# A change to a kernel

A Trainium2 kernel in raw Bass. Each change is traced through the code before it is run; then its result is given, and at the end why.

## The inputs

From the reference program:

~~~python
D_MODEL = 1024
BATCH = 1
SEQ = 512
DEPTH = 1
DEC_BATCH = 8
DEC_SEQ = 4
PAST_LEN = 256
PAGE_SIZE = 128
A_HEADS = 4
A_DQK = 128
A_DV = 256
A_CHUNK = 64
B_HEADS = 16
B_KV = 4
B_REP = B_HEADS // B_KV
B_HD = 64
CMP_BLOCK = 64
SEL_BLOCK = 64
N_SEL = 16
WINDOW = 512
SEL_QBLOCK = 64
WIN_QBLOCK = 128
P_HEADS = 8
P_NKEYS = 128
P_EXPERTS = P_NKEYS * P_NKEYS
P_DKEY = 256
P_DHALF = P_DKEY // 2
P_TOPK = 16
P_TBLOCK = 256
DN_ALPHA = (2.0 * DEPTH) ** 0.25
DN_BETA = (8.0 * DEPTH) ** -0.25
LN_EPS = 1e-5
NEG = -1e30
SPLIT_SIZES = (A_HEADS * A_DQK, A_HEADS * A_DQK, A_HEADS * A_DV, A_HEADS, A_HEADS, A_HEADS * A_DV,
               B_HEADS * B_HD, 2 * B_KV * B_HD, 2 * B_KV * B_HD, 2 * B_KV * B_HD, 3 * B_HEADS)
D_IN = sum(SPLIT_SIZES)
kernel_name = "hybrid_mlstm_nsa_peer_step"
~~~

The reference program's inputs, by name, type and shape:

~~~text
x_prompt: float32 [1, 512, 1024]
x_sample: float32 [8, 4, 1024]
cache_cmp_kv: float32 [20, 128, 2, 4, 64]
cache_slc_kv: float32 [20, 128, 2, 4, 64]
cache_win_kv: float32 [8, 256, 2, 4, 64]
state_C: float32 [8, 4, 128, 256]
state_n: float32 [8, 4, 128]
state_m: float32 [8, 4]
page_table: int32 [8, 2]
w_in: float32 [1024, 5688]
b_in: float32 [5688]
norm_a_g: float32 [1024]
nsa_pe: float32 [2, 64, 64]
nsa_w_cmp: float32 [2, 64, 64, 64]
w_br_a: float32 [1024, 1024]
w_br_b: float32 [1024, 1024]
w_merge: float32 [1024, 2048]
w_out: float32 [1024, 1024]
ln1_g: float32 [1024]
ln1_b: float32 [1024]
peer_wq: float32 [1024, 2048]
peer_keys: float32 [8, 2, 128, 128]
peer_u: float32 [16384, 1024]
peer_v: float32 [16384, 1024]
ln2_g: float32 [1024]
ln2_b: float32 [1024]
~~~

## The kernel

This version passes the check below. Parts that the changes do not touch are left out, as marked.

~~~python
from contextlib import ExitStack
import numpy as np
import concourse.bass as bass
from concourse import mybir
ALU = mybir.AluOpType
ACT = mybir.ActivationFunctionType
AX = mybir.AxisListType
F32 = mybir.dt.float32
F32R = mybir.dt.float32r
I32 = mybir.dt.int32
U32 = mybir.dt.uint32
P = 128
D = 1024
DC = D // P
TP = 512
# ... lines 16 to 24 left out
AH, DQK, DV = 4, 128, 256
BH, KV, REP, HD = 16, 4, 4, 64
# ... lines 27 to 31 left out
SLOPES = [2.0 ** (-8.0 * (h + 1) / BH) for h in range(BH)]
# ... lines 33 to 38 left out
    def add(self, k=1):
# ... lines 40 to 43 left out
class Semaphores:
    def __init__(self, nc):
        self.nc, self.made = nc, []
    def __call__(self, name):
        self.made.append(self.nc.alloc_semaphore(name))
# ... lines 49 to 53 left out
    def at(name, off, shape, dt=F32):
        return nc.alloc_sbuf_tensor_at(name, shape, dt, offset=SB0 + 4 * off)
    s = Names()
    s.at = at
# ... lines 58 to 65 left out
    s.bqT = at("bqT", 5632, [P, BH // 2, T])
# ... lines 67 to 90 left out
def stage_project(nc, s, io):
    at = s.at
# ... lines 93 to 98 left out
    cbias = at("col_bias", w0 + 7744, [P, 40])
# ... lines 100 to 121 left out
    sem = Semaphores(nc)
    with ExitStack() as ctx:
# ... lines 124 to 147 left out
        def _(sp):
# ... lines 149 to 155 left out
            sp.dma_start(cbias[:, :], io.b_cols).then_inc(b_in, 16)
# ... lines 157 to 163 left out
        def _(pe):
# ... lines 165 to 226 left out
            for k, (name, i) in enumerate(TILES):
# ... lines 228 to 236 left out
        def _(dve):
            dve.memset(s.vn[:, :, :, DV:DV + 1], 1.0).then_inc(ones_set, 1)
            dve.memset(s.ifn[:, :, :], 0.0).then_inc(ones_set, 1)
            def low(g):
                dve.wait_ge(wh_done, g + 1)
                dve.tensor_tensor(w_lo[:, g % 3, :], w_raw[:, g % 3, :], w_hi[:, g % 2, :].bitcast(F32),
                                  ALU.subtract).then_inc(wl_done, 1)
            low(0)
            for dc in range(DC):
                dve.wait_ge(xh_done, dc + 1)
# ... lines 247 to 253 stand in the diff
                for g in range(group_at[k] + 1, min(g1 + 1, NGROUPS)):
                    low(g)
                u = unit_at[k]
                if name == "v" or name == "sv":
                    b = row_no[name, i]
                    for t in range(NT):
                        rows = ROWS[t]
# ... lines 261 to 271 left out
                bcol = cbias[:, tile_at[k]:tile_at[k] + 1]
                for half in range(2):
# ... lines 274 to 288 left out
                    else:
                        dst = {"q": s.qT, "k": s.kT, "bq": s.bqT}[name]
                        dve.tensor_scalar(dst[:, i, toks], src, bcol, scale[name], ALU.add, ALU.mult).then_inc(dve_done, 1)
# ... lines 292 to 306 left out
        def _(act):
            def high(g):
# ... lines 309 to 311 left out
                act.copy(w_hi[:, g % 2, :], w_raw[:, g % 3, :]).then_inc(wh_done, 1)
            def turned_gates():
# ... lines 314 to 316 left out
                act.copy(s.ifn[:, 0:4, :], src[:, :, 0:8])
                act.copy(s.ifn[0:TS, 4, :], tr[0:TS, 1, 4 * NIG:4 * NIG + 8])
                act.copy(s.gat[:, 0:4, :], src[:, :, 8:NIG])
                act.copy(s.gat[0:TS, 4, :], tr[0:TS, 1, 4 * NIG + 8:5 * NIG]).then_inc(turn_done, 1)
            def turned_keys(t):
                r = ROWS[t]
                act.wait_ge(turn_psum, t + 2)
                act.copy(s.kn[0:r, t, :], tr[0:r, t % 2, :]).then_inc(turn_done, 1)
            high(0)
            for dc in range(DC):
                act.wait_ge(x_in[dc], 16)
                act.copy(s.xTh[:, dc, :], x_raw[:, dc, :]).then_inc(xh_done, 1)
            for k, (name, i) in enumerate(TILES):
# ... lines 330 to 335 left out
                if name in ACT_TILES:
# ... lines 337 to 342 left out
                    for half in range(2):
# ... lines 344 to 346 left out
                        if name == "o":
                            act.activation(s.oT[:, i, t0:t0 + nt], src, ACT.Sigmoid, bias=bcol).then_inc(act_done, 1)
                        else:
                            act.activation(stage[:, i % 2, t0:t0 + nt], src, ACT.Identity, bias=bcol).then_inc(act_done, 1)
# ... lines 351 to 355 left out
            def link(ins):
                ins.then_inc(const_step, 1)
                pool.wait_ge(const_step, step.add())
# ... lines 359 to 411 left out
def stage_mlstm(nc, s, io):
    at, r4 = s.at, s.free
# ... lines 414 to 458 left out
    sem = Semaphores(nc)
    with ExitStack() as ctx:
# ... lines 461 to 469 left out
        v.dist_ready = sem("dist_ready")
# ... lines 471 to 473 left out
        v.scores = sem("scores")
# ... lines 475 to 499 left out
        ps = ctx.enter_context(nc.psum_tensor("ps_m", [P, 8, 512], F32))
# ... lines 501 to 511 left out
        def _(pool):
# ... lines 513 to 517 left out
            for h in range(AH):
                pool.wait_ge(v.pc_ready, h + 1)
                pool.dma_start(io.p_C[0, h].rearrange("p (a b) -> p a b", a=4), s.kn[:, 0:4, h * DQK:h * DQK + 64]).then_inc(v.c_out, 16)
# ... lines 521 to 530 left out
        def _(pe):
# ... lines 532 to 559 left out
            for h in range(AH):
# ... lines 561 to 571 left out
                pe.matmul(ps[0:TS, 4, 384:384 + TS], s.kT[:, h, TP:T], s.qT[:, h, TP:T], start=True, stop=True)\
                  .then_inc(v.scores, 1)
# ... lines 574 to 606 left out
            pe.transpose(ps[0:AH, 4, 0:DQK], pn[:, :], s.ident[:, :]).then_inc(v.n_turned, 1)
# ... lines 608 to 619 left out
        def _(dve):
            step = Count()
            def link(ins):
                ins.then_inc(v.chain, 1)
                dve.wait_ge(v.chain, step.add())
# ... lines 625 to 630 left out
            dve.tensor_tensor(lf[:, :, :], t2[:, :, :], lf[:, :, :], ALU.subtract).then_inc(v.lf_ready, 1)
# ... lines 632 to 663 left out
            dve.tensor_tensor(abr[:, :], m0[:, :], ms[:, :, DS - 1], ALU.subtract).then_inc(v.m_ready, 1)
# ... lines 665 to 669 left out
            for h in range(AH):
# ... lines 671 to 674 left out
                for i in range(4):
                    dve.tensor_scalar(ew[:, offs[i]:offs[i] + widths[i]], ps[:, 0, i * P:TP], an[:, i, h:h + 1], 0.0,
                                      ALU.subtract, ALU.max).then_inc(v.dist_ready, 1)
                dve.tensor_scalar(ews[:, :], ps[0:TS, 1, 0:TS], an[0:TS, 4, h:h + 1], 0.0, ALU.subtract, ALU.max)\
                   .then_inc(v.dist_ready, 1)
                link(dve.tensor_copy(mT[:, :], ps[:, 0, TP - 1:TP]))
                dve.tensor_scalar(wt[:, :], an[:, 0:4, h], mT[:, 0:1], None, ALU.subtract).then_inc(v.wt_in, 1)
# ... lines 682 to 693 left out
                dve.wait_ge(v.scores, h + 1)
# ... lines 695 to 754 left out
            dve.tensor_copy(pnrow[:, :], ps[0:AH, 4, 0:DQK]).then_inc(v.n_copied, 1)
# ... lines 756 to 762 left out
        def _(act):
            act.wait_ge(v.gate_ready, 1)
            act.activation(t1[:, :, :], t1[:, :, :], ACT.Exp, scale=-1.0).then_inc(v.act_chain, 1)
            act.wait_ge(v.act_chain, 1)
            act.activation(lf[:, :, :], t1[:, :, :], ACT.Ln, bias=1.0).then_inc(v.act_chain, 1)
# ... lines 768 to 772 left out
            act.activation(wsi[:, 0, :], wsl[:, :], ACT.Exp).then_inc(v.cols_read, 1)
            for h in range(AH):
                for i in range(5):
                    act.wait_ge(v.dist_ready, 5 * h + i + 1)
                    x = ew[:, offs[i]:offs[i] + widths[i]] if i < 4 else ews[:, :]
                    act.activation(x, x, ACT.Exp, scale=-1.0).then_inc(v.weight_ready, 1)
                act.wait_ge(v.wt_in, h + 1)
                act.activation(wt[:, :], wt[:, :], ACT.Exp).then_inc(v.wt_ready, 1)
# ... lines 781 to 785 left out
    at = s.at
    s.ybT = at("ybT", 25728, [P, DC, T])
    s.kcP = at("kcP", 30080, [P, KV, 8])
    s.kcS = at("kcS", 30112, [HD, DB, KV, 4])
    s.vbd = at("vbd", 30240, [P, BH, HD])
    s.vcn = at("vcn", 31264, [8, 4, KV, HD])
    s.hm = at("hm", 32288, [P, BH])
    s.gden = at("gden", 32304, [P, NT, 48])
    s.att = 36992
def stage_compress(nc, s, io):
    place_attention(s)
    at, a0 = s.at, s.att
# ... lines 798 to 807 left out
    sem = Semaphores(nc)
    with ExitStack() as ctx:
# ... lines 810 to 813 left out
        ps = ctx.enter_context(nc.psum_tensor("ps_c", [P, 8, 512], F32))
# ... lines 815 to 827 left out
        def _(pool):
            pool.affine_select(out=s.hm[:, :], in_=s.ones[:, 0:BH], compare_op=ALU.is_ge, fill=0.0, base=0,
                               pattern=[[-8, BH]], channel_multiplier=1).then_inc(masks, 1)
            pool.wait_ge(masks, 1)
            pool.affine_select(out=s.hm[:, :], in_=s.hm[:, :], compare_op=ALU.is_ge, fill=0.0, base=7,
                               pattern=[[8, BH]], channel_multiplier=-1)
            for h in range(BH):
                last = pool.memset(slope_row[:, h:h + 1], -SLOPES[h])
# ... lines 836 to 859 left out
        def _(dve):
            step = Count()
            def link(ins):
                ins.then_inc(chain, 1)
                dve.wait_ge(chain, step.add())
# ... lines 865 to 873 left out
            for r in range(REP):
# ... lines 875 to 885 left out
            link(dve.tensor_copy(s.vbd[:, 0, :], ps[:, 7, 0:HD]))
            for h in range(BH - 1, -1, -1):
                dve.tensor_scalar(s.vbd[:, h, :], s.vbd[:, 0, :], s.hm[:, h:h + 1], None, ALU.mult)
            last = None
            for q in range(2):
                last = dve.tensor_copy(s.vcn[:, 2 * q:2 * q + 2, :, :].rearrange("k j g e -> k (j g e)"), ps[0:8, 4 + q, :])
            last.then_inc(v_read, 1)
    sem.clear()
def half_of(x, h):
# ... lines 895 to 918 stand in the diff
        made, dist_ready, chain = sem("dist_made"), sem("dist_ready2"), sem("att_chain")
# ... lines 920 to 927 stand in the diff
        @block.gpsimd
        def _(pool):
            pool.iota(dist[:, :], pattern=[[-1, TP]], base=384, channel_multiplier=1,
                      allow_small_or_imprecise_dtypes=True)
            pool.iota(cdist[:, :, :], pattern=[[P, 4], [-CB, 8]], base=1 - CB, channel_multiplier=1,
                      allow_small_or_imprecise_dtypes=True).then_inc(made, 1)
            pool.wait_ge(made, 1)
            pool.affine_select(out=dist[:, :], in_=dist[:, :], compare_op=ALU.is_ge, fill=BIG, base=384,
                               pattern=[[-1, TP]], channel_multiplier=1)
            pool.affine_select(out=valid[:, :, :], in_=s.ones[:, 0:32].rearrange("p (i n) -> p i n", i=4),
                               compare_op=ALU.is_ge, fill=0.0, base=1 - CB, pattern=[[P, 4], [-CB, 8]],
# ... lines 939 to 984 stand in the diff
            scores(1)
            pe.wait_ge(pc_ready, 1)
            for i in range(4):
                last = pe.transpose(ps[:, 7, i * P:(i + 1) * P], pc[:, i, :, :].rearrange("p h n -> p (h n)"),
                                    s.ident[:, :])
            last.then_inc(pcT_psum, 1)
            for u in range(NU):
                if u + 2 < NU:
                    scores(u + 2)
                turn(u)
                if u >= 1:
                    output(u - 1)
            output(NU - 1)
        @block.vector
        def _(dve):
            step = Count()
            def link(ins):
                ins.then_inc(chain, 1)
                dve.wait_ge(chain, step.add())
            dve.wait_ge(gate_exp, 1)
            dve.tensor_scalar(s.gden[:, 0:4, :], s.gden[:, 0:4, :], 1.0, None, ALU.add)
            link(dve.tensor_scalar(s.gden[0:TS, 4, :], s.gden[0:TS, 4, :], 1.0, None, ALU.add))
            dve.wait_ge(dist_ready, 1)
            for i in range(4):
                last = dve.tensor_tensor(cb[:, i, :, :], cdist[:, i, :].unsqueeze(1).broadcast_to([P, BH, 8]),
                                         s.slope_row[:, :].unsqueeze(2).broadcast_to([P, BH, 8]), ALU.mult)
            link(last)
            def flat(x):
                return x[:, :, :, :].rearrange("p i h n -> p (i h) n")
# ... lines 1014 to 1020 stand in the diff
            dve.tensor_tensor(flat(pc), flat(pc), cmf.unsqueeze(2).broadcast_to([P, 64, 8]), ALU.subtract)\
               .then_inc(cexp_in, 1)
            dve.wait_ge(cexp_done, 1)
            link(dve.tensor_reduce(cmf, flat(pc), AX.X, ALU.add))
            link(dve.tensor_tensor(cm[:, :, :], cm[:, :, :], s.gden[:, 0:4, 0:BH], ALU.mult))
            link(dve.reciprocal(cmf, cmf))
            link(dve.tensor_tensor(flat(pc), flat(pc), cmf.unsqueeze(2).broadcast_to([P, 64, 8]), ALU.mult))
            for i in range(4):
# ... lines 1029 to 1101 stand in the diff
    at, a0, f0 = s.at, s.att, 30240
    W = 2 * PAST + TS
    qs = at("qs", a0, [HD, 4, BH, 8])
    rows = at("kv_rows", a0 + 512, [P, 2, 2, 4, 2 * KV * HD])
    kt = at("kt_s", a0 + 8704, [HD, 2, 2, KV, PAST])
    ex = at("ex_s", a0 + 12800, [P, 2, W])
    pt = at("pt_s", a0 + 13888, [P, 2, 4 * P])
    ptn = at("ptn", a0 + 14912, [TS, 2, P])
    pcs = at("pcs", a0 + 15168, [P, 8])
    pctT = at("pcsT", a0 + 15176, [8, P])
    bias = at("bias_s", a0 + 15304, [P, W])
    newd = at("newd", a0 + 15848, [P, 4, TS])
    gd = at("gd", a0 + 15976, [P, 4, 4])
    tmp = at("gtmp", a0 + 15992, [P, 3, BH])
    cbias = at("cbias_s", a0 + 16040, [P, 8])
    cols = at("cols_s", a0 + 16048, [P, 16])
    icol = at("icol", a0 + 16064, [P, 8], I32)
    mx = at("mx_s", a0 + 16072, [P, 8])
    table = at("table_s", a0 + 16080, [1, DB * NPG], I32)
    nv = at("nv", a0 + 16096, [P, 4])
    sel = at("sel", f0, [TS, 4, BH, 8])
    v1 = at("nv1", f0 + 512, [P, 4, TS])
    v2 = at("nv2", f0 + 640, [P, 4, TS])
    keysT = [s.kslT, s.kwiT]
    vals = [s.vsl, s.vwi]
    slope, t4, b2, nb2, t8 = (cols[:, i:i + 1] for i in range(5))
    sem = Semaphores(nc)
    with ExitStack() as ctx:
# ... lines 1130 to 1133 left out
        c_psum, s_psum, s_max, s_exp, s_scaled = sem("sc_psum"), sem("ss_psum"), sem("ss_max"), sem("ss_exp"), sem("ss_scaled")
        t_psum, t_dve, t_act, o_psum, o_done = sem("st_psum"), sem("st_dve"), sem("st_act"), sem("so_psum"), sem("so_done")
        ps = ctx.enter_context(nc.psum_tensor("ps_s", [P, 8 * 512], F32))
        block = ctx.enter_context(nc.Block())
        @block.sync
        def _(sp):
            sp.dma_start(table[:, :], io.page_table.rearrange("b n -> (b n)").unsqueeze(0)).then_inc(table_in, 16)
            sp.wait_ge(table_in, 16)
            for j in range(4):
                if j >= 2:
                    sp.wait_ge(o_psum, j - 1)
# ... lines 1145 to 1152 left out
        def _(pool):
            pool.iota(icol[:, 0:1], pattern=[[0, 1]], base=0, channel_multiplier=1)
            pool.iota(bias[:, 0:512], pattern=[[0, 2], [-1, PAST]], base=PAST, channel_multiplier=0,
# ... lines 1156 to 1158 left out
            pool.iota(cbias[:, :], pattern=[[0, 2], [-CB, 4]], base=PAST - CB + 1, channel_multiplier=0,
# ... lines 1160 to 1162 left out
            pool.affine_select(out=sel[:, :, :, :], in_=sel[:, :, :, :], compare_op=ALU.is_equal, fill=0.0, base=0,
                               pattern=[[-8, 4], [0, BH], [-1, 8]], channel_multiplier=1).then_inc(sel_ready, 1)
        @block.tensor
        def _(pe):
            pe.wait_ge(sel_ready, 2)
            for j in range(4):
                last = pe.matmul(ps[:, 6 * 512 + 48 * j:6 * 512 + 48 * (j + 1)],
                                 sel[:, j, :, :].rearrange("w h t -> w (h t)"), s.gden[0:TS, 4, :], start=True, stop=True)
            last.then_inc(gd_psum, 1)
            for j in range(4):
# ... lines 1173 to 1189 left out
                for g in range(KV):
                    q = qs[:, j, 4 * g:4 * g + 4, :].rearrange("d h t -> d (h t)")
# ... lines 1192 to 1196 left out
                if j:
                    pe.wait_ge(s_max, j)
                for br in range(2):
                    o = (2 + 2 * br) * 512
                    for g in range(KV):
                        q = qs[:, j, 4 * g:4 * g + 4, :].rearrange("d h t -> d (h t)")
                        pe.matmul(ps[32 * g:32 * g + 32, o:o + 512], q, kt[:, br, :, g, :], start=True, stop=True)
                        last = pe.matmul(ps[32 * g:32 * g + 32, o + 512:o + W], q, keysT[br][0:HD, g, TP:T], start=True,
                                         stop=True)
                last.then_inc(s_psum, 1)
                pe.wait_ge(s_scaled, j + 1)
                for br in range(2):
                    for c in range(4):
                        pe.transpose(ps[:, br * 512 + c * P:br * 512 + (c + 1) * P], ex[:, br, c * P:(c + 1) * P],
                                     s.ident[:, :])
                    pe.transpose(ps[0:TS, 7 * 512 + br * P:7 * 512 + (br + 1) * P], ex[:, br, 512:W], s.ident[:, :])
                pe.transpose(ps[0:8, 7 * 512 + 256:7 * 512 + 384], pcs[:, :], s.ident[:, :]).then_inc(t_psum, 1)
                pe.wait_ge(t_dve, j + 1)
                pe.wait_ge(t_act, j + 1)
                if j:
                    pe.wait_ge(o_done, j)
                else:
                    pe.wait_ge(gd_read, 1)
                for g in range(KV):
# ... lines 1221 to 1223 left out
                    for br in range(2):
                        for c in range(4):
                            pe.matmul(out, rows[:, j % 2, br, c, (KV + g) * HD:(KV + g + 1) * HD],
                                      pt[:, br, c * P + 32 * g:c * P + 32 * (g + 1)], start=False, stop=False)
                        last = pe.matmul(out, vals[br][0:TS, 4, g * HD:(g + 1) * HD], ptn[:, br, r], start=False,
                                         stop=(br == 1))
                last.then_inc(o_psum, 1)
        def keys_out(eng, copy, j, parity, done):
            for m in range(8 * j + parity, 8 * (j + 1), 2):
                eng.wait_ge(k_psum, m + 1)
                if j:
                    eng.wait_ge(s_psum, j)
                br, c = (m % 8) // 4, m % 4
                dst = kt[:, br, c // 2, :, (c % 2) * P:(c % 2 + 1) * P]
                copy(dst, ps[0:HD, (m % 2) * 512:(m % 2 + 1) * 512].rearrange("d (g t) -> d g t", g=KV)).then_inc(done, 1)
        @block.vector
        def _(dve):
            step = Count()
            def link(ins):
                ins.then_inc(chain, 1)
# ... lines 1244 to 1251 stand in the diff
            dve.tensor_scalar(icol[:, 2:3], icol[:, 0:1], 2, 1, ALU.logical_shift_right, ALU.bitwise_and)
            dve.tensor_scalar(icol[:, 3:4], icol[:, 0:1], 7, None, ALU.bitwise_and)
            link(dve.tensor_tensor(tmp[:, 0, :], s.hm[:, :], s.slope_row[:, :], ALU.mult))
            dve.tensor_copy(t4, icol[:, 1:2])
            dve.tensor_copy(b2, icol[:, 2:3])
            dve.tensor_copy(t8, icol[:, 3:4])
            link(dve.tensor_reduce(slope, tmp[:, 0, :], AX.X, ALU.add))
            dve.tensor_scalar(b2, b2, BIG, None, ALU.mult)
            link(dve.tensor_scalar(newd[:, :, :], newd[:, :, :], t8, None, ALU.add))
            link(dve.tensor_scalar(nb2, b2, -1.0, BIG, ALU.mult, ALU.add))
            for wrong, c in ((b2, 0), (nb2, 1)):
                x = bias[:, c * PAST:(c + 1) * PAST]
                link(dve.tensor_scalar(x, x, t4, wrong, ALU.add, ALU.add))
                link(dve.tensor_scalar(x, x, slope, None, ALU.mult))
                x = cbias[:, 4 * c:4 * c + 4]
# ... lines 1267 to 1274 left out
            for j in range(4):
                link(dve.tensor_tensor(tmp[:, :, :], ps[:, 6 * 512 + 48 * j:6 * 512 + 48 * (j + 1)]
                                       .rearrange("p (b h) -> p b h", b=3),
                                       s.hm[:, :].unsqueeze(1).broadcast_to([P, 3, BH]), ALU.mult))
                link(dve.tensor_reduce(gd[:, j, 0:3], tmp[:, :, :], AX.X, ALU.add))
            dve.tensor_copy(nv[:, 0:1], gd[:, 0, 0:1]).then_inc(gd_read, 1)
            for j in range(4):
                keys_out(dve, dve.tensor_copy, j, 0, k_even)
                link(dve.tensor_copy(bias[:, 512:W], newd[:, j, :]))
                dve.wait_ge(c_psum, j + 1)
                dve.tensor_tensor_reduce(out=pcs[:, :], in0=ps[:, 7 * 512 + 384:7 * 512 + 392], in1=cbias[:, :],
                                         scale=1.0, scalar=-3e38, op0=ALU.add, op1=ALU.max, accum_out=mx[:, 0:1])
                dve.wait_ge(s_psum, j + 1)
                for br in range(2):
                    o = (2 + 2 * br) * 512
                    last = dve.tensor_tensor_reduce(out=ex[:, br, :], in0=ps[:, o:o + W], in1=bias[:, :], scale=1.0,
                                                    scalar=-3e38, op0=ALU.add, op1=ALU.max,
                                                    accum_out=mx[:, 1 + br:2 + br])
                link(last)
                dve.tensor_scalar(mx[:, 0:3], mx[:, 0:3], -1.0, None, ALU.mult).then_inc(s_max, 1)
                dve.wait_ge(s_exp, j + 1)
                link(dve.tensor_tensor(cols[:, 8:11], cols[:, 8:11], gd[:, j, 0:3], ALU.mult))
                link(dve.reciprocal(cols[:, 8:11], cols[:, 8:11]))
                dve.tensor_scalar(pcs[:, :], pcs[:, :], cols[:, 8:9], None, ALU.mult)
                for br in range(2):
                    last = dve.tensor_scalar(ex[:, br, :], ex[:, br, :], cols[:, 9 + br:10 + br], None, ALU.mult)
                last.then_inc(s_scaled, 1)
                dve.wait_ge(t_psum, j + 1)
                dve.tensor_copy(pt[:, 0, :], ps[:, 0:512])
# ... lines 1304 to 1306 left out
                dve.wait_ge(o_psum, j + 1)
                o = ps[0:HD, 6 * 512:6 * 512 + P].rearrange("d (q e t) -> d q e t", q=BH // 2, e=2)
                for e in range(2):
                    last = dve.tensor_copy(s.ybT[HD * e:HD * (e + 1), :, TP + 8 * j:TP + 8 * (j + 1)], o[:, :, e, :])
                last.then_inc(o_done, 1)
        @block.scalar
        def _(act):
            for j in range(4):
                keys_out(act, act.copy, j, 1, k_odd)
                act.wait_ge(s_max, j + 1)
                act.activation(pcs[:, :], pcs[:, :], ACT.Exp, bias=mx[:, 0:1], accum_out=cols[:, 8:9])
                for br in range(2):
                    last = act.activation(ex[:, br, :], ex[:, br, :], ACT.Exp, bias=mx[:, 1 + br:2 + br],
                                          accum_out=cols[:, 9 + br:10 + br])
                last.then_inc(s_exp, 1)
                act.wait_ge(t_psum, j + 1)
                act.copy(pt[:, 1, :], ps[:, 512:1024]).then_inc(t_act, 1)
    sem.clear()
def stage_merge(nc, s, io):
    at = s.at
# ... lines 1327 to 1346 left out
    sem = Semaphores(nc)
    with ExitStack() as ctx:
# ... lines 1349 to 1351 left out
        ps = ctx.enter_context(nc.psum_tensor("ps_g", [P, 8, 512], F32))
# ... lines 1353 to 1382 left out
        def _(act):
            def high(q, m):
# ... lines 1385 to 1387 left out
                act.copy(w_hi[:, q % 2, m, :, :], w_raw[:, q % 2, m, :, :]).then_inc(wh_done, 1)
# ... lines 1389 to 1406 left out
        def _(dve):
            def low(q, m):
                dve.wait_ge(wh_done, 4 * q + m + 1)
                dve.tensor_tensor(w_lo[:, q % 2, m, :, :], w_raw[:, q % 2, m, :, :], w_hi[:, q % 2, m, :, :].bitcast(F32),
                                  ALU.subtract).then_inc(wl_done, 1)
# ... lines 1412 to 1437 left out
def norm_rows(dve, link, x, st, mv, rs, eps_done, sqrt_done, n, g, b, rows):
# ... lines 1439 to 1441 left out
    dve.tensor_scalar(rs[0:rows, 0:1], mv[0:rows, 1:2], LN_EPS, None, ALU.add).then_inc(eps_done, 1)
# ... lines 1443 to 1449 left out
def stage_norm1(nc, s, io):
    at = s.at
    s.q_ring = at("q_ring", 14000, [P, 3, DC, QW])
    s.keysT = at("keysT", 20144, [P, NQ, P])
# ... lines 1454 to 1458 left out
    rs = at("ln1_rs", 28872, [P, 2])
# ... lines 1460 to 1462 left out
    sem = Semaphores(nc)
    with ExitStack() as ctx:
        x_in, gb_in, o_psum, o_read, chain, eps_done, sqrt_done = ([sem("n_x0"), sem("n_x1")], sem("n_gb"), sem("n_psum"),
                                                                  sem("n_read"), sem("n_chain"), sem("n_eps"), sem("n_sqrt"))
        h_ready, h_sent, t_psum, t_hi, t_lo = sem("n_h"), [sem("n_sent0"), sem("n_sent1")], sem("n_tp"), sem("n_hi"), sem("n_lo")
        wo_in = [sem("wo_in0"), sem("wo_in1")]
        ps = ctx.enter_context(nc.psum_tensor("ps_n", [P, 8, 512], F32))
# ... lines 1470 to 1473 left out
        def _(sp):
# ... lines 1475 to 1483 left out
            for q in range(3):
                sp.dma_start(s.q_ring[:, q, :, :], io.peer_wq[:, q * QW:(q + 1) * QW].rearrange("(c p) n -> p c n", p=P))\
                  .then_inc(s.wq_in[q], 16)
                if q == 0:
                    sp.dma_start(s.keysT[:, :, :], io.peer_keysT).then_inc(s.keys_in, 16)
# ... lines 1489 to 1496 left out
        def _(pe):
            def turn(t):
                pe.wait_ge(h_ready, t + 1)
                for q in range(2):
# ... lines 1501 to 1507 left out
                    last.then_inc(t_psum, 1)
            for t in range(NT):
# ... lines 1510 to 1517 left out
                last.then_inc(o_psum, 1)
# ... lines 1519 to 1522 left out
        def _(dve):
            step = Count()
            def link(ins):
                ins.then_inc(chain, 1)
                dve.wait_ge(chain, step.add())
            def low(t):
                for q in range(2):
# ... lines 1530 to 1533 left out
                    dve.tensor_tensor(s.hTl[:, cs, ts], src, s.hTh[:, cs, ts].bitcast(F32), ALU.subtract).then_inc(t_lo, 1)
            dve.wait_ge(gb_in, 32)
            for t in range(NT):
                r = ROWS[t]
                dve.wait_ge(o_psum, t + 1)
                dve.wait_ge(x_in[t % 2], 16 * (t // 2 + 1))
                if t >= 2:
                    dve.wait_ge(h_sent[t % 2], 16 * (t // 2))
                    dve.wait_ge(t_psum, 2 * (t - 1))
# ... lines 1543 to 1553 left out
        def _(act):
            def high(t):
                for q in range(2):
                    n = 2 * t + q
                    act.wait_ge(t_psum, n + 1)
# ... lines 1559 to 1564 left out
            for t in range(NT):
                r = ROWS[t]
                act.wait_ge(eps_done, t + 1)
                act.activation(rs[0:r, 0:1], rs[0:r, 0:1], ACT.Sqrt).then_inc(sqrt_done, 1)
# ... lines 1569 to 1586 left out
def stage_peer(nc, s, io):
    at = s.at
    ring, keysT = s.q_ring, s.keysT
# ... lines 1590 to 1646 left out
    rs = at("ln2_rs", 33704, [P, 2])
# ... lines 1648 to 1652 left out
    sem = Semaphores(nc)
    with ExitStack() as ctx:
# ... lines 1655 to 1676 left out
        o_psum, y_psum, hr_in = sem("eo_psum"), sem("ey_psum"), sem("hr_in")
        eps_done, sqrt_done, y_ready, y_sent = sem("y_eps"), sem("y_sqrt"), sem("y_ready"), sem("y_sent")
        ps = ctx.enter_context(nc.psum_tensor("ps_e", [P, 8, 512], F32))
# ... lines 1680 to 1751 left out
        def _(pool):
# ... lines 1753 to 1762 left out
            for n in range(NCH):
                pool.wait_ge(uh_done, n + 1)
                pool.tensor_tensor(u_lo[:, n % UB, :, :], u_raw[:, n % UB, :, :], u_hi[:, n % UB, :, :].bitcast(F32),
                                   ALU.subtract).then_inc(ul_done, 1)
# ... lines 1767 to 1788 left out
            for g in range(2, NG):
                pool.wait_ge(o_psum, GJ * (g - 1))
                load_v(g)
        @block.tensor
        def _(pe):
# ... lines 1794 to 1878 left out
            for g in range(NG):
                if g < NG - 1:
                    for c in range(GJ):
# ... lines 1882 to 1887 left out
                        last.then_inc(o_psum, 1)
# ... lines 1889 to 1896 left out
        def _(act):
            def high(n):
                act.wait_ge(u_in[n % UB], 16 * (n // UB + 1))
                act.copy(u_hi[:, n % UB, :, :], u_raw[:, n % UB, :, :]).then_inc(uh_done, 1)
# ... lines 1901 to 1905 left out
            def gate_copy(q):
# ... lines 1907 to 1911 left out
                act.copy(dst, ps[:, 2 + q % 2, :].rearrange("p (t g j) -> p t g j", t=4, j=GJ)).then_inc(g_done, 1)
            def v_high(g, c):
                act.wait_ge(v_in[g % 2], 16 * (g // 2 + 1))
                act.copy(v_hi[g % 2][:, c, :], v_raw[g % 2][:, c, :]).then_inc(vh_done, 1)
            def w_high(g, c):
                act.wait_ge(w_mul, GJ * g + c + 1)
                act.copy(whi[g % 2][:, c, :], wt[:, c % 2, :]).then_inc(wh_done, 1)
            high(0)
            high(1)
            for u in range(2 * NQ):
# ... lines 1922 to 1925 left out
                act.copy(qt[:, x % 4, (u % 2) * HALF:(u % 2 + 1) * HALF], ps[:, u % 4, 0:HALF]).then_inc(q_done, 1)
# ... lines 1927 to 1935 left out
            for n in range(NCH):
# ... lines 1937 to 1939 left out
                if n == E_AT:
                    for t in range(NT):
                        r = ROWS[t]
                        act.wait_ge(e_in, t + 1)
                        act.activation(res[0:r, t, 0, :, :], res[0:r, t, 0, :, :], ACT.Exp).then_inc(e_done, 1)
# ... lines 1945 to 1963 left out
            act.activation(rs[:, 0:1], rs[:, 0:1], ACT.Sqrt).then_inc(sqrt_done, 1)
            for g in range(1, NG):
                if g == 1:
                    act.wait_ge(h_psum, NCH)
                for c in range(GJ):
                    v_high(g, c)
                    if g >= 2 and c == 0:
                        act.wait_ge(o_psum, GJ * (g - 1))
                    w_high(g, c)
            for t in range(4):
                act.wait_ge(eps_done, t + 2)
                act.activation(rs[:, 0:1], rs[:, 0:1], ACT.Sqrt).then_inc(sqrt_done, 1)
        @block.vector
        def _(dve):
            step = Count()
            def link(ins):
                ins.then_inc(chain, 1)
                dve.wait_ge(chain, step.add())
# ... lines 1982 to 2026 left out
            def sample_dot(j):
                dve.wait_ge(row_in[j % GR], 16 * (j // GR + 1))
                dve.wait_ge(hb_in[j % HR], 16 * (j // HR + 1))
                dve.tensor_tensor_reduce(out=grow[:, j % GR, :], in0=grow[:, j % GR, :], in1=hb[:, j % HR, :], scale=1.0,
                                         scalar=0.0, op0=ALU.mult, op1=ALU.add,
                                         accum_out=hid[:, j:j + 1]).then_inc(hid_done, 1)
# ... lines 2033 to 2041 left out
            def lows(g, c):
                n = GJ * g + c
                dve.wait_ge(vh_done, n + 1)
                dve.tensor_tensor(v_lo[g % 2][:, c, :], v_raw[g % 2][:, c, :], v_hi[g % 2][:, c, :].bitcast(F32),
                                  ALU.subtract).then_inc(vl_done, 1)
                dve.wait_ge(wh_done, n + 1)
                dve.tensor_tensor(wlo[g % 2][:, c, :], wt[:, c % 2, :], whi[g % 2][:, c, :].bitcast(F32),
                                  ALU.subtract).then_inc(w_done, 1)
            def norm_stats(y):
# ... lines 2051 to 2053 left out
                dve.tensor_scalar(rs[:, 0:1], mv[:, 1:2], LN_EPS, None, ALU.add).then_inc(eps_done, 1)
# ... lines 2055 to 2061 left out
            for n in range(NT * NQ // 4):
# ... lines 2063 to 2071 left out
                if grp == 3:
                    dve.tensor_tensor(res[0:r, t, 0, :, :], top2[0:r, t, :, :],
                                      top2[0:r, t, :, 0:1].broadcast_to([r, PH, TOPK]), ALU.subtract).then_inc(e_in, 1)
# ... lines 2075 to 2198 left out
def lay_projection(laid):
# ... lines 2200 to 2202 left out
    for name, i in TILES:
# ... lines 2204 to 2208 left out
        block, bias = np.zeros((D, P), np.float32), np.zeros(P, np.float32)
# ... lines 2210 to 2251 left out
~~~

## The check

Each version is built for the chip and then run in the instruction-level simulator with its race detector on. The run must end, and the outputs must be finite and agree with the reference within bounds. A version can fail by a data race, a semaphore race, a deadlock, NaN or inf, wrong values, a read of memory that it has not written, or a refusal by the build. The simulator fills memory that was never written with NaN and refuses most reads of bytes that still belong to an earlier tile. The race detector takes semaphore waits and drains, with what follows from them, as order. Queue order serves between TensorE's matmuls and transposes, except in the row-tile case below; on another engine it does not order a compute instruction's write after an earlier compute instruction's read, whatever the distance. It also counts as data races, when nothing orders them, two engines on one PSUM bank and 32-partition quadrant, reads included; two matmuls from different row tiles of one tiling mode into one bank and quadrant; and two Pool instructions in which different Q7 cores both read or both write the same 16 partitions, the cores being counted from each operand's start partition. A wait on an engine's compute instruction covers its earlier compute instructions. Most reads of SBUF or PSUM bytes last written under another tensor's name are refused, padding included.

## Change 1, to the kernel above

~~~diff
--- before.py
+++ after.py
@@ -247,7 +247,7 @@
                 dve.tensor_tensor(s.xTl[:, dc, :], x_raw[:, dc, :], s.xTh[:, dc, :].bitcast(F32), ALU.subtract)\
                    .then_inc(xl_done, 1)
             dve.wait_ge(b_in, 64)
-            scale = {"q": 1.0, "k": DQK ** -0.5, "bq": HD ** -0.5}
+            scale = {"q": 1.0, "k": DQK ** -0.5, "bq": -HD ** -0.5}
             kdup = 0
             for k, (name, i) in enumerate(TILES):
                 g1 = group_at[k] + (NGR if name in ROW_BLOCKS else 1)
@@ -895,24 +895,24 @@
     return x[HD * (h % 2):HD * (h % 2) + HD]
 def stage_attend_prompt(nc, s, io):
     at, a0 = s.at, s.att
+    EB = 4
+    NP = BH // 2
     dist = at("dist", a0, [P, TP])
-    bias = at("abias", a0 + 512, [P, 2, TP])
-    EB = 3
-    ex = at("ex", a0 + 7352, [P, EB, 2, TP])
-    pt = at("pt", a0 + 3584, [P, 2, 2, TP])
-    pc = at("pc", a0 + 5632, [P, 4, BH, 8])
-    pcT = at("pcT", a0 + 6144, [P, TP])
-    cdist = at("cdist", a0 + 6656, [P, 4, 8])
-    valid = at("cvalid", a0 + 6688, [P, 4, 8])
-    cb = at("cbias", a0 + 6720, [P, 4, BH, 8])
-    cm = at("cmax", a0 + 7232, [P, 4, BH])
-    mx = at("amx", a0 + 7296, [P, 2 * EB])
-    nm = at("anm", a0 + 7304, [P, 2 * EB])
-    rs = at("ars", a0 + 7312, [P, 2 * EB])
-    rr = at("arr", a0 + 7320, [P, 2 * EB])
+    bias = at("abias", a0 + 512, [P, 2, 2, TP])
+    pt = at("pt", a0 + 2560, [P, 2, 2, TP])
+    pc = at("pc", a0 + 4608, [P, 4, BH, 8])
+    pcT = at("pcT", a0 + 5120, [P, TP])
+    cdist = at("cdist", a0 + 5632, [P, 4, 8])
+    valid = at("cvalid", a0 + 5664, [P, 4, 8])
+    cb = at("cbias", a0 + 5696, [P, 4, BH, 8])
+    cm = at("cmax", a0 + 6208, [P, 4, BH])
+    mx = at("amx", a0 + 6272, [P, EB, 2])
+    rs = at("ars", a0 + 6280, [P, EB // 2, 2, 2])
+    rr = at("arr", a0 + 6288, [P, EB // 2, 2, 2])
+    ex = at("ex", a0 + 6304, [P, EB, 2, TP])
     keysT = [s.kslT, s.kwiT]
     vals = [s.vsl, s.vwi]
-    units = [(h, i) for h in range(BH) for i in range(4)]
+    units = [(p, i, br) for p in range(NP) for i in range(4) for br in range(2)]
     NU = len(units)
     sem = Semaphores(nc)
     with ExitStack() as ctx:
@@ -920,8 +920,8 @@
         cs_psum, cexp_in, cexp_done, pc_ready, pcT_psum, pcT_ready = (sem("cs_psum"), sem("cexp_in"), sem("cexp_done"),
                                                                      sem("pc_ready2"), sem("pcT_psum"), sem("pcT_ready"))
         gate_exp, bias_ready = sem("gate_exp"), sem("bias_ready")
-        s_psum, s_max, s_exp, s_scaled, t_psum, t_done, o_psum, o_done = (
-            sem("s_psum"), sem("s_max"), sem("s_exp"), sem("s_scaled"), sem("t_psum"), sem("t_done"), sem("o_psum"),
+        s_psum, s_min, s_exp, s_scaled, t_psum, t_done, o_psum, o_done = (
+            sem("s_psum"), sem("s_min"), sem("s_exp"), sem("s_scaled"), sem("t_psum"), sem("t_done"), sem("o_psum"),
             sem("o_done"))
         ps = ctx.enter_context(nc.psum_tensor("ps_a", [P, 8, 512], F32))
         block = ctx.enter_context(nc.Block())
@@ -939,46 +939,54 @@
                                channel_multiplier=1)
             pool.affine_select(out=cdist[:, :, :], in_=cdist[:, :, :], compare_op=ALU.is_ge, fill=BIG, base=1 - CB,
                                pattern=[[P, 4], [-CB, 8]], channel_multiplier=1).then_inc(dist_ready, 1)
+            pool.wait_ge(dist_ready, 1)
+            for p in range(NP):
+                if p >= 2:
+                    pool.wait_ge(s_min, 8 * (p - 1))
+                for e in range(2):
+                    pool.tensor_scalar(bias[:, p % 2, e, :], dist[:, :], SLOPES[2 * p + e], None, ALU.mult)\
+                        .then_inc(bias_ready, 1)
         @block.tensor
         def _(pe):
             for i in range(4):
                 for h in range(BH):
-                    o = (i * (BH // 2) + h // 2) * 8
+                    o = (i * NP + h // 2) * 8
                     last = pe.matmul(ps[:, 6 + h % 2, o:o + 8], half_of(s.bqT, h)[:, h // 2, i * P:(i + 1) * P],
                                      half_of(s.kcP, h)[:, h // REP, :], start=True, stop=True)
             last.then_inc(cs_psum, 1)
             def scores(u):
-                h, i = units[u]
+                p, i, br = units[u]
                 if u >= 2:
-                    pe.wait_ge(s_max, u - 1)
-                for br in range(2):
-                    last = pe.matmul(ps[:, 2 * (u % 2) + br, 0:(i + 1) * P], half_of(s.bqT, h)[:, h // 2, i * P:(i + 1) * P],
-                                     half_of(keysT[br], h)[:, h // REP, 0:(i + 1) * P], start=True, stop=True)
+                    pe.wait_ge(s_min, u - 1)
+                for e in range(2):
+                    last = pe.matmul(ps[:, 2 * (u % 2) + e, 0:(i + 1) * P], half_of(s.bqT, e)[:, p, i * P:(i + 1) * P],
+                                     half_of(keysT[br], e)[:, 2 * p // REP, 0:(i + 1) * P], start=True, stop=True)
                 last.then_inc(s_psum, 1)
             def turn(u):
-                h, i = units[u]
+                p, i, br = units[u]
                 pe.wait_ge(s_scaled, u + 1)
                 if u >= 1:
                     pe.wait_ge(t_done, u)
-                for br in range(2):
+                for e in range(2):
                     for c in range(i + 1):
-                        last = pe.transpose(ps[:, 4 + br, c * P:(c + 1) * P], ex[:, u % EB, br, c * P:(c + 1) * P],
+                        last = pe.transpose(ps[:, 4 + e, c * P:(c + 1) * P], ex[:, u % EB, e, c * P:(c + 1) * P],
                                             s.ident[:, :])
                 last.then_inc(t_psum, 1)
             def output(u):
-                h, i = units[u]
-                pair = h // 2
+                p, i, br = units[u]
                 if u == 0:
                     pe.wait_ge(pcT_ready, 1)
-                if h % 2 == 0 and i == 0 and pair >= 2:
-                    pe.wait_ge(o_done, pair - 1)
+                if i == 0 and br == 0:
+                    if p >= 2:
+                        pe.wait_ge(o_done, p - 1)
+                    pe.matmul(ps[:, 6 + p % 2, :], s.vbd[:, 2 * p:2 * p + 2, :].rearrange("p h d -> p (h d)"), pcT[:, :],
+                              start=True, stop=False)
                 pe.wait_ge(t_done, u + 1)
-                out = ps[64 * (h % 2):64 * (h % 2) + HD, 6 + pair % 2, i * P:(i + 1) * P]
-                pe.matmul(out, s.vbd[:, h, :], pcT[:, i * P:(i + 1) * P], start=True, stop=False)
-                g = h // REP
-                for br in range(2):
-                    for c in range(i + 1):
-                        last = pe.matmul(out, vals[br][:, c, g * HD:(g + 1) * HD], pt[:, u % 2, br, c * P:(c + 1) * P],
+                g = 2 * p // REP
+                for c in range(i + 1):
+                    for e in range(2):
+                        last = pe.matmul(ps[HD * e:HD * (e + 1), 6 + p % 2, i * P:(i + 1) * P],
+                                         vals[br][:, c, g * HD:(g + 1) * HD], pt[:, u % 2, e, c * P:(c + 1) * P],
                                          start=False, stop=(br == 1 and c == i))
                 last.then_inc(o_psum, 1)
             scores(0)
@@ -1014,7 +1022,8 @@
             dve.wait_ge(cs_psum, 1)
             for e in range(2):
                 pair = [x[:, :, :, :].rearrange("p i (q e) n -> p e (i q) n", e=2)[:, e] for x in (pc, cb)]
-                last = dve.tensor_tensor(pair[0], ps[:, 6 + e, 0:256].rearrange("p (x n) -> p x n", n=8), pair[1], ALU.add)
+                last = dve.tensor_tensor(pair[0], pair[1], ps[:, 6 + e, 0:256].rearrange("p (x n) -> p x n", n=8),
+                                         ALU.subtract)
             link(last)
             cmf = cm[:, :, :].rearrange("p i h -> p (i h)")
             link(dve.tensor_reduce(cmf, flat(pc), AX.X, ALU.max))
@@ -1029,73 +1038,71 @@
                 last = dve.tensor_tensor(pc[:, i, :, :], pc[:, i, :, :],
                                          valid[:, i, :].unsqueeze(1).broadcast_to([P, BH, 8]), ALU.mult)
             last.then_inc(pc_ready, 1)
-            def maxima(u):
-                h, i = units[u]
+            def minima(u):
+                p, i, br = units[u]
                 w = (i + 1) * P
-                if i == 0:
-                    dve.wait_ge(bias_ready, h + 1)
+                if i == 0 and br == 0:
+                    dve.wait_ge(bias_ready, 2 * (p + 1))
                 dve.wait_ge(s_psum, u + 1)
                 if u >= EB:
                     dve.wait_ge(t_psum, u - EB + 1)
-                o = 2 * (u % EB)
+                for e in range(2):
+                    last = dve.tensor_tensor_reduce(out=ex[:, u % EB, e, 0:w], in0=ps[:, 2 * (u % 2) + e, 0:w],
+                                                    in1=bias[:, p % 2, e, TP - w:TP], scale=1.0, scalar=3e38, op0=ALU.add,
+                                                    op1=ALU.min, accum_out=mx[:, u % EB, e:e + 1])
+                last.then_inc(s_min, 1)
+            def scale(v):
+                p, i, _ = units[2 * v]
+                w, o = (i + 1) * P, v % (EB // 2)
+                dve.wait_ge(s_exp, 2 * v + 2)
+                gd = s.gden[:, i, :].rearrange("p (b h) -> p b h", b=3)[:, 1:3, 2 * p:2 * p + 2]
+                link(dve.tensor_tensor(rr[:, o, :, :], rs[:, o, :, :], gd, ALU.mult))
+                link(dve.reciprocal(rr[:, o, :, :], rr[:, o, :, :]))
                 for br in range(2):
-                    last = dve.tensor_tensor_reduce(out=ex[:, u % EB, br, 0:w], in0=ps[:, 2 * (u % 2) + br, 0:w],
-                                                    in1=bias[:, h % 2, TP - w:TP], scale=1.0, scalar=-3e38, op0=ALU.add,
-                                                    op1=ALU.max, accum_out=mx[:, o + br:o + br + 1])
-                link(last)
-                dve.tensor_scalar(nm[:, o:o + 2], mx[:, o:o + 2], -1.0, None, ALU.mult).then_inc(s_max, 1)
-            def scale(u):
-                h, i = units[u]
-                w, o = (i + 1) * P, 2 * (u % EB)
-                dve.wait_ge(s_exp, u + 1)
-                gd = s.gden[:, i, :].rearrange("p (b h) -> p b h", b=3)[:, 1:3, h]
-                link(dve.tensor_tensor(rr[:, o:o + 2], rs[:, o:o + 2], gd, ALU.mult))
-                link(dve.reciprocal(rr[:, o:o + 2], rr[:, o:o + 2]))
-                for br in range(2):
-                    x = ex[:, u % EB, br, 0:w]
-                    last = dve.tensor_scalar(x, x, rr[:, o + br:o + br + 1], None, ALU.mult)
-                last.then_inc(s_scaled, 1)
+                    for e in range(2):
+                        x = ex[:, (2 * v + br) % EB, e, 0:w]
+                        last = dve.tensor_scalar(x, x, rr[:, o, br, e:e + 1], None, ALU.mult)
+                    last.then_inc(s_scaled, 1)
             dve.wait_ge(pcT_psum, 1)
             dve.tensor_copy(pcT[:, :], ps[:, 7, :]).then_inc(pcT_ready, 1)
-            maxima(0)
-            for u in range(NU):
-                if u + 1 < NU:
-                    maxima(u + 1)
-                scale(u)
+            minima(0)
+            minima(1)
+            for v in range(NU // 2):
+                if 2 * v + 2 < NU:
+                    minima(2 * v + 2)
+                    minima(2 * v + 3)
+                scale(v)
         @block.scalar
         def _(act):
             act.activation(s.gden[:, 0:4, :], s.gat[:, 0:4, :], ACT.Exp, scale=-1.0)
             act.activation(s.gden[0:TS, 4, :], s.gat[0:TS, 4, :], ACT.Exp, scale=-1.0).then_inc(gate_exp, 1)
             act.wait_ge(cexp_in, 1)
             act.activation(pc[:, :, :, :], pc[:, :, :, :], ACT.Exp).then_inc(cexp_done, 1)
-            act.wait_ge(dist_ready, 1)
-            for h in range(2):
-                act.mul(bias[:, h, :], dist[:, :], -SLOPES[h]).then_inc(bias_ready, 1)
             def copy_turned(u):
-                h, i = units[u]
+                p, i, br = units[u]
                 w = (i + 1) * P
                 act.wait_ge(t_psum, u + 1)
                 if u >= 2:
                     act.wait_ge(o_psum, u - 1)
-                for br in range(2):
-                    last = act.copy(pt[:, u % 2, br, 0:w], ps[:, 4 + br, 0:w])
+                for e in range(2):
+                    last = act.copy(pt[:, u % 2, e, 0:w], ps[:, 4 + e, 0:w])
                 last.then_inc(t_done, 1)
-                if h % 2 == 1 and i == 3:
-                    pair = h // 2
+                if i == 3 and br == 1:
                     act.wait_ge(o_psum, u + 1)
-                    act.copy(s.ybT[:, pair, 0:TP], ps[:, 6 + pair % 2, :]).then_inc(o_done, 1)
-            for u, (h, i) in enumerate(units):
-                act.wait_ge(s_max, u + 1)
-                w, o = (i + 1) * P, 2 * (u % EB)
-                for br in range(2):
-                    x = ex[:, u % EB, br, 0:w]
-                    last = act.activation(x, x, ACT.Exp, bias=nm[:, o + br:o + br + 1],
-                                          accum_out=rs[:, o + br:o + br + 1])
+                    act.copy(s.ybT[:, p, 0:TP], ps[:, 6 + p % 2, :]).then_inc(o_done, 1)
+            for u, (p, i, br) in enumerate(units):
+                act.wait_ge(s_min, u + 1)
+                w = (i + 1) * P
+                if br == 0 and u >= EB:
+                    act.wait_ge(s_scaled, u - EB + 2)
+                for e in range(2):
+                    x = ex[:, u % EB, e, 0:w]
+                    last = act.activation(x, x, ACT.Exp, scale=-1.0, bias=mx[:, u % EB, e:e + 1],
+                                          accum_out=rs[:, (u // 2) % (EB // 2), br, e:e + 1])
                 last.then_inc(s_exp, 1)
-                if i == 3 and h + 2 < BH:
-                    act.mul(bias[:, h % 2, :], dist[:, :], -SLOPES[h + 2]).then_inc(bias_ready, 1)
-                if u >= 1:
-                    copy_turned(u - 1)
+                if u >= 2:
+                    copy_turned(u - 2)
+            copy_turned(NU - 2)
             copy_turned(NU - 1)
     sem.clear()
 def stage_attend_samples(nc, s, io):
@@ -1244,8 +1251,9 @@
                 dve.wait_ge(chain, step.add())
             for j in range(4):
                 for e in range(2):
-                    last = dve.tensor_copy(qs[:, j, :, :].rearrange("d (q e) t -> d q e t", e=2)[:, :, e, :],
-                                           s.bqT[HD * e:HD * (e + 1), :, TP + 8 * j:TP + 8 * (j + 1)])
+                    last = dve.tensor_scalar(qs[:, j, :, :].rearrange("d (q e) t -> d q e t", e=2)[:, :, e, :],
+                                             s.bqT[HD * e:HD * (e + 1), :, TP + 8 * j:TP + 8 * (j + 1)], -1.0, None,
+                                             ALU.mult)
             last.then_inc(qs_ready, 1)
             dve.wait_ge(made, 1)
             dve.tensor_scalar(icol[:, 1:2], icol[:, 0:1], 3, None, ALU.bitwise_and)
~~~

### Trace

1. Hunks in order.
 - stage_project: `scale["bq"]` becomes `-HD ** -0.5`, so bqT changes sign.
 - stage_attend_prompt layout: EB 3→4, NP=8, bias doubled to [P,2,2,TP], nm dropped, mx/rs/rr reshaped, ex moved to a0+6304, units become (p,i,br), NU=64.
 - Semaphore s_max is renamed s_min.
 - Pool: builds bias into slots p%2, signals bias_ready, waits s_min.
 - PE: compressed scores index, `scores`, `turn`, `output`; banks 0-3, 4-5, 6-7.
 - DVE: compressed bias by subtract; `minima`, `scale(v)`, new main loop.
 - ACT: bias muls removed, Exp with scale=-1.0, `copy_turned` two units behind, new wait on s_scaled.
 - stage_attend_samples: qs made by tensor_scalar times -1.0.

2. Sign of bq. Python reads `-HD ** -0.5` as -(64**-0.5) = -0.125. Its users are the prompt scores, the prompt compressed scores and the sample qs. The qs copy multiplies by -1.0, so samples see the old value. In the prompt, ps = -score. The compressed form is `pair[1]` minus ps = cb + score, the old value. One PSUM input and one SBUF input are a legal pair. All bqT users printed are covered.

3. Layout in words from a0. bias 512..2560, pt 2560..4608, pc 4608..5120, pcT ..5632, cdist ..5664, valid ..5696, cb 5696..6208, cm 6208..6272, mx 6272..6280, rs 6280..6288, rr 6288..6296, ex 6304..10400. The old ex ended at 7352+3072=10424. No overlap and no growth.

4. Pool bias. `pool.wait_ge(dist_ready, 1)` stands after the cdist select that increments it, and a wait on an engine's compute instruction covers its earlier compute instructions, so the select on dist is covered. The product uses +SLOPES, with BIG for masked keys, and ps + bias = -(score - slope*dist): minimum and Exp(-x + min) give the softmax. Slot reuse: p=2 waits s_min 8. Pair 0 is units 0..7, giving s_min = 8 after its last minima. p=7 waits 48, which is the end of pair 5. DVE waits bias_ready 2(p+1), and both halves come from Pool alone. The operands of the Pool instruction lie in SBUF, where that engine may read and write. Closed by those two waits.

5. PE score banks. `ps[:, 2 * (u % 2) + e, ...]`: e=0 reads partitions 0-63, e=1 reads 64-127, so the row tiles differ but so do the banks. Unit u+2 returns to the same bank with the same row tile, after s_min u+1. The head group 2p//REP equals (2p+1)//REP for REP=4. No bank conflict here.

6. Output accumulation. At (i=0, br=0) a matmul with start=True fills bank 6+p%2, all 128 partitions by 512 columns. By the Trainium skill's PSUM page this clears the bits of that bank and then sets those of the columns written; on the chip the later start=False matmuls into 64-partition halves therefore add. The bank is reused after `o_done` p-1: for p=2 that is pair 0's copy. For p=0 and p=1, bank 7's earlier reader is the pcT copy, closed by `pe.wait_ge(pcT_ready, 1)` at u=0. Bank 6's reader, the compressed subtract, precedes pc_ready, which PE waits for.

7. ACT-side buffers. ex slot u%4: minima(4) waits t_psum 1, that is turn(0) complete. rs slot (u//2)%2: at u=4 ACT waits s_scaled 2, both increments of scale(0), so rs slot 0 has been read. mx slot u%4 at minima(4): ACT's read of mx for u=0 precedes s_exp, then scale(0), then turn(0), then t_psum 1. Ordered by chain.

8. Does the main loop advance? The DVE now runs
`minima(0)`, `minima(1)`, then for v=0: `minima(2)`, `minima(3)`, `scale(0)`.
`minima(u)` waits `s_psum, u + 1`. s_psum has one increment per `scores(u)`.
The PE driver is printed between the hunks: `scores(0)`, `scores(1)`, the pc turns, then per u: `if u + 2 < NU: scores(u + 2)`, `turn(u)`, `if u >= 1: output(u - 1)`. Is it truly unchanged? The PE hunk goes from 46 to 54 lines, an offset of +8, and the next hunk begins at 1014 → 1022, again +8. So those lines stay.

9. Run by hand.
 PE: scores(0) → s_psum 1; scores(1) → s_psum 2; pc_ready 1 arrives; pcT_psum 1.
 DVE: pcT copied, minima(0) → s_min 1, minima(1) → s_min 2.
 PE u=0: scores(2) waits s_min 1, met → s_psum 3. Then turn(0): `pe.wait_ge(s_scaled, 1)`.
 DVE v=0: minima(2) needs s_psum 3, met → s_min 3. minima(3) needs s_psum 4.
 s_psum 4 comes only from scores(3), issued at PE u=1, after turn(0).
 s_scaled 1 comes only from scale(0), after minima(3) on the DVE.
 PE waits for DVE and DVE waits for PE.

10. Can something else break the cycle? s_scaled is incremented only in `scale(v)`; s_psum only in `scores`. Both streams run their waits in program order. TensorE's reordering pulls weight loads ahead of matmuls, per the Trainium skill's TensorE page; it passes no semaphore wait in another instruction's place. ACT at u=0,1 gives s_exp 2, at u=2 its Exp runs, then `copy_turned(0)` waits t_psum 1, which needs turn(0). Pool stops at p=2 on s_min 8 with s_min at 3. Every engine of the block is stopped. In the old order maxima(u+1) preceded scale(u), one unit ahead, within the two that PE supplies; the new loop asks for three ahead of scale(0).

11. Is a fault met before this point? The gate exps, cdist, cb and pc chains keep their waits. Removal of the ACT bias muls takes away its dist_ready wait, and no remaining printed ACT line reads dist. The `link` removed from minima guarded the nm product, which is gone. No race found up to the stop.

12. Sample stage: qs operand is SBUF bqT, times an immediate; e=1 reads partitions 64-127 and writes 0-63 with one tensor input, as the copy did. Nothing there is reached.

13. Weighing: the only fault found is the cycle turn(0) → scale(0) → minima(3) → scores(3) → turn(0). It depends on no timing and is met on every schedule at the first trip of the prompt attention loop. The forecast is a deadlock.

Verdict before the run: it deadlocks (chance of passing: 2 in 100).

### Result

The version deadlocked.

~~~text
DeadlockException: Deadlock detected!
simulate(): machine quiescent with 47 timeline(s) still parked — deadlock:
  core 0 I-4482: parked on SemWait { wait: SyncWait { sync_type: semaphore, id: 116, ant_name: Some("s_min"), wait_mode: sem_ge_imm, wait_value: Some(8), wait_reg: None }, receive_overhead_ns: 35 }
  core 0 I-4578: parked on SemWait { wait: SyncWait { sync_type: semaphore, id: 118, ant_name: Some("s_scaled"), wait_mode: sem_ge_imm, wait_value: Some(1), wait_reg: None }, receive_overhead_ns: 29 }
[cut]
~~~

## Why change 1 failed

Another version passed the same check. Against the failing version:

~~~diff
--- before.py
+++ after.py
@@ -987,7 +987,7 @@
                     for e in range(2):
                         last = pe.matmul(ps[HD * e:HD * (e + 1), 6 + p % 2, i * P:(i + 1) * P],
                                          vals[br][:, c, g * HD:(g + 1) * HD], pt[:, u % 2, e, c * P:(c + 1) * P],
-                                         start=False, stop=(br == 1 and c == i))
+                                         start=False, stop=(i == 3 and br == 1 and c == i))
                 last.then_inc(o_psum, 1)
             scores(0)
             scores(1)
@@ -997,8 +997,9 @@
                                     s.ident[:, :])
             last.then_inc(pcT_psum, 1)
             for u in range(NU):
-                if u + 2 < NU:
+                if u % 2 == 0 and u + 2 < NU:
                     scores(u + 2)
+                    scores(u + 3)
                 turn(u)
                 if u >= 1:
                     output(u - 1)
~~~

The fault is a cycle between the TensorE and VectorE streams. TensorE runs `scores(0)` and `scores(1)`, then at u=0 `scores(2)`, so s_psum reaches 3. It then enters `turn(0)`, which waits for s_scaled 1.

VectorE runs `minima(0)`, `minima(1)`, `minima(2)`, then `minima(3)`, which needs s_psum 4. Only `scores(3)` gives that, and it stands after `turn(0)`. The first s_scaled comes from `scale(0)`, which stands after `minima(3)`.

The message shows two of the parked waits. I-4578 waits for s_scaled 1, which is `turn(0)`. I-4482 waits for s_min 8, which is the Pool wait at p=2, a victim. The VectorE wait is likely in the cut part. In the kernel before the change, `maxima(u + 1)` ran only one unit ahead of `scale(u)`, and TensorE supplied two.

The repair issues `scores(u + 2)` and `scores(u + 3)` together on even u, before `turn(u)`. At u=0 `scores(3)` needs s_min 2, already given, so s_psum reaches 4 and `scale(0)` runs. At u=60 the pair is 62 and 63, the last units. This cures the cycle.

The deciding rule comes from the code: each engine meets its waits in program order. A chip would hang too, since the skill page on hangs lists unsatisfiable semaphore waits as a cause.

The trace in hindsight. The forecast was right. Step 9 decided it, with step 8 establishing from the hunk offsets that the TensorE driver loop was unchanged, and step 10 excluding any other source of s_psum or s_scaled. 

The message confirms step 9's TensorE wait for s_scaled 1 and step 10's Pool wait for s_min 8. The value 3 for s_min and the VectorE wait for s_psum 4 follow from the code and are not in the printed message.

Steps 2 to 7 and 12, on signs, layout and slot reuse, are not settled by the failing run, which stopped in the first trip. The passing version keeps those lines, apart from the matmul's stop flag, and passed.

To carry over. When a consumer loop is regrouped to take two units per trip, count how many units it demands before its first release, and compare that with how many the producer issues before it waits for that release.
